# A change to a kernel

A Trainium2 kernel in Tile for eight cores. Each change is traced through the code before it is run; then its result is given, and at the end why.

## The inputs

From the reference program:

~~~python
D_MODEL = 1024
BATCH = 1
SEQ = 512
DEPTH = 2
CHUNK = 64
N_META = 16
N_MIXERS = 2
ATTN_WINDOW = 128
WINDOW_CHUNKS = ATTN_WINDOW // CHUNK
HEAD_DIM = 64
N_Q_HEADS = D_MODEL // HEAD_DIM
N_KV_HEADS = N_Q_HEADS // 4
GQA_GROUP = N_Q_HEADS // N_KV_HEADS
Q_DIM = N_Q_HEADS * HEAD_DIM
KV_DIM = N_KV_HEADS * HEAD_DIM
QKV_DIM = Q_DIM + 2 * KV_DIM
GLA_HEADS = 4
GLA_KEY_DIM = D_MODEL // 2
GLA_VAL_DIM = D_MODEL
GLA_DK = GLA_KEY_DIM // GLA_HEADS
GLA_DV = GLA_VAL_DIM // GLA_HEADS
GLA_GATE_RANK = 16
GLA_TAU = 16.0
GLA_IN_DIM = 2 * GLA_KEY_DIM + 2 * GLA_VAL_DIM + GLA_GATE_RANK
N_GROUPS = 4
EXPERTS_PER_GROUP = 4
N_EXPERTS = N_GROUPS * EXPERTS_PER_GROUP
TOP_K = 2
D_EXPERT = D_MODEL // 4
DEEPNORM_ALPHA = (2 * DEPTH) ** 0.25
DEEPNORM_BETA = (8 * DEPTH) ** -0.25
LN_EPS = 1e-5
RMS_EPS = 1e-6
N_ATTN_LAYERS = (DEPTH + 1) // 2
N_GLA_LAYERS = DEPTH // 2
kernel_name = "hybrid_swa_sink_gla_hier_moe_deepnorm"
_drawn_inputs = setup_float32
def setup_float32(seed: int = 0) -> dict:
    key = jax.random.key(0)
    ks = jax.random.split(key, 24)
    def w(k, shape, fan_in, gain=1.0):
        return jax.random.normal(k, shape, jnp.float32) * (fan_in ** -0.5) * gain
    na, ng = N_ATTN_LAYERS, N_GLA_LAYERS
    return {
        'x': jax.random.normal(ks[0], (BATCH, SEQ, D_MODEL), jnp.float32),
        'meta_tokens': jax.random.normal(ks[1], (N_META, D_MODEL), jnp.float32),
        'attn_w_in': w(ks[2], (na, D_MODEL, QKV_DIM), D_MODEL),
        'attn_sinks': 0.5 * jax.random.normal(ks[3], (na, N_Q_HEADS), jnp.float32),
        'attn_w_out': w(ks[4], (na, Q_DIM, D_MODEL), Q_DIM, DEEPNORM_BETA),
        'gla_w_in': w(ks[5], (ng, D_MODEL, GLA_IN_DIM), D_MODEL),
        'gla_w_gate_up': w(ks[6], (ng, GLA_GATE_RANK, GLA_KEY_DIM), GLA_GATE_RANK),
        'gla_b_gate': 0.1 * jax.random.normal(ks[7], (ng, GLA_KEY_DIM), jnp.float32),
        'gla_norm_g': 1.0 + 0.02 * jax.random.normal(ks[8], (ng, GLA_VAL_DIM), jnp.float32),
        'gla_w_out': w(ks[9], (ng, GLA_VAL_DIM, D_MODEL), GLA_VAL_DIM, DEEPNORM_BETA),
        'moe_w_group': w(ks[10], (DEPTH, D_MODEL, N_GROUPS), D_MODEL),
        'moe_b_group': 0.01 * jax.random.normal(ks[11], (DEPTH, N_GROUPS), jnp.float32),
        'moe_w_router': w(ks[12], (DEPTH, N_GROUPS, D_MODEL, EXPERTS_PER_GROUP), D_MODEL),
        'moe_b_router': 0.01 * jax.random.normal(ks[13], (DEPTH, N_GROUPS, EXPERTS_PER_GROUP), jnp.float32),
        'moe_w_gate': w(ks[14], (DEPTH, N_EXPERTS, D_MODEL, D_EXPERT), D_MODEL),
        'moe_w_up': w(ks[15], (DEPTH, N_EXPERTS, D_MODEL, D_EXPERT), D_MODEL),
        'moe_w_down': w(ks[16], (DEPTH, N_EXPERTS, D_EXPERT, D_MODEL), D_EXPERT, DEEPNORM_BETA),
        'ln_g': 1.0 + 0.02 * jax.random.normal(ks[17], (DEPTH, 2, D_MODEL), jnp.float32),
        'ln_b': 0.02 * jax.random.normal(ks[18], (DEPTH, 2, D_MODEL), jnp.float32),
    }
def setup_float32(seed=0):
    import zlib
    import numpy as np
    out = dict(_drawn_inputs(seed))
    spreads = {}
    factors = {'attn_sinks': 6.341,
     'gla_b_gate': 4.829,
     'gla_norm_g': 8.0,
     'moe_b_group': 5.502,
     'moe_b_router': 8.0}
    for name, (base, spread) in spreads.items():
        noise = np.random.default_rng([zlib.crc32(name.encode()), seed]).standard_normal(out[name].shape)
        drawn = base * np.exp(spread * noise) if base else spread * noise
        out[name] = __import__('jax').numpy.asarray(drawn.astype(out[name].dtype))
    for name, factor in factors.items():
        out[name] = (out[name] * factor).astype(out[name].dtype)
    return out
def setup_inputs():
    return {k: jnp.asarray(v).astype(jnp.bfloat16) for k, v in setup_float32(0).items()}
~~~

## The kernel

This version passes the check below. Parts that the changes do not touch are left out, as marked.

~~~python
import ml_dtypes
import numpy as np
import concourse.bass as bass
from concourse import mybir
F32 = mybir.dt.float32
BF16 = mybir.dt.bfloat16
AF = mybir.ActivationFunctionType
ALU = mybir.AluOpType
AX = mybir.AxisListType
GROUPS = [list(range(8))]
D = 1024
KT = 8
T = 80
NM = 16
C = 20
ALPHA = 4.0 ** 0.25
LN_EPS = 1e-5
RMS_EPS = 1e-6
def input_shard_spec():
    return {}
def _tables():
    own = np.arange(8)[:, None] * 64 + NM + np.arange(64)[None, :]
# ... lines 23 to 38 left out
def kernel(tc, ins, outs):
# ... lines 40 to 45 left out
    with (
        tc.tile_pool(name="wts", bufs=1) as wp,
        tc.tile_pool(name="act", bufs=1) as ap,
        tc.tile_pool(name="ps", bufs=5, space=bass.MemoryType.PSUM) as pp,
        tc.tile_pool(name="psm", bufs=1, space=bass.MemoryType.PSUM) as pm,
        tc.tile_pool(name="psw", bufs=1, space=bass.MemoryType.PSUM) as pw,
        tc.manual_schedule(),
    ):
        def bank(shape, dt=F32):
            return pp.tile(shape, dt, name="bk", tag="bk")
        def mbank(n):
            return pm.tile([T, 512], F32, name="mx", tag=f"mx{n}")
        sync = nc.sync.dma_start
        def run(dense):
            def cols(src, lo, n, name, tag=None):
                w = wp.tile([128, KT, n], BF16, name=name, tag=tag or name)
                sync(out=w[:], in_=src[:, lo:lo + n].rearrange("(k p) n -> p k n", p=128))
                return w
            warm_in = ap.tile([128, 512], BF16, name="warm_in")
            nc.vector.memset(warm_in[:], 0.0)
            warm_out = pw.tile([128, 512], F32, name="warm_out")
            def warm(n):
                for _ in range(n):
                    nc.tensor.matmul(warm_out[:], lhsT=warm_in[:, 0:128], rhs=warm_in[:], start=True, stop=True)
            awi = ins["attn_w_in"][0]
            xm = ap.tile([T, D], BF16, name="xm")
            xp = ap.tile([64, D], BF16, name="xp")
            dist = ap.tile([T, 144], F32, name="dist")
            m0 = ap.tile([128, 2], F32, name="m0")
            cstb = ap.tile([128, 3, 128], BF16, name="cstb")
            sinkb = ap.tile([T, 16], BF16, name="sinkb")
# ... lines 77 to 90 left out
            def load_rows(src, name):
                out = []
                for q in range(4):
                    w = wp.tile([128, 2, D], BF16, name=f"{name}{q}", tag=f"ao{q}")
                    d = sync(out=w[:], in_=src[q * 256:(q + 1) * 256, :].rearrange("(k p) n -> p k n", p=128))
                    out.append(w)
                    if q == 0:
                        first = d
                return out, first
            wAO, _ = load_rows(ins["attn_w_out"][0], "wAO")
            wr = ap.tile([128, 2, 5, 32], BF16, name="wr")
            g8 = ap.tile([128, 2, 2, 8], BF16, name="g8")
            brow = ap.tile([1, 2, 20], BF16, name="brow")
            rows = ap.tile([76, 128], BF16, name="rows")
# ... lines 105 to 116 left out
            ]
            lng_b = [None] * 4
            lnb_b = [None] * 4
            def load_ln(i, inst=None):
                g_ = ap.tile([T, D], BF16, name=f"lng{i}")
                b_ = ap.tile([T, D], BF16, name=f"lnb{i}")
                d = sync(out=g_[:], in_=ins["ln_g"][i // 2, i % 2:i % 2 + 1, :].to_broadcast([T, D]))
                if inst is not None:
                    after([d], inst)
                sync(out=b_[:], in_=ins["ln_b"][i // 2, i % 2:i % 2 + 1, :].to_broadcast([T, D]))
                lng_b[i] = g_
                lnb_b[i] = b_
            wg, wu, wd = {}, {}, {}
            def load_moe(i, inst=None):
# ... lines 131 to 133 left out
                for e in range(2):
                    ts = []
                    for j, (nm, kk) in enumerate((("moe_w_gate", KT), ("moe_w_up", KT), ("moe_w_down", 2))):
                        t = wp.tile([128, kk, 2048 // kk], BF16, name=f"m{i}{e}{j}", tag=f"{pre}{e * 3 + j}")
# ... lines 138 to 146 left out
            alI = ap.tile([128, 128], F32, name="alI")
            nc.gpsimd.tensor_scalar(out=alI[:], in0=cstb[:, 0, :], scalar1=ALPHA, scalar2=None, op0=ALU.mult)
            alH = ap.tile([128, 128], BF16, name="alH")
            nc.gpsimd.tensor_copy(alH[:], alI[:])
            alL = ap.tile([128, 128], BF16, name="alL")
            nc.gpsimd.tensor_tensor(out=alL[:], in0=alI[:], in1=alH[:], op=ALU.subtract)
            for j in (0, 1, 3, 4, 5, 6, 2):
                pool_loads[j]()
            cst = ap.tile([128, 3, 128], F32, name="cst")
            ident = cst[:, 0, :]
            iota1 = ap.tile([T, 16, C], F32, name="iota1")
            ones32 = ap.tile([128, 128], F32, name="ones32")
            onesb = ap.tile([128, 128], BF16, name="onesb")
            sink = ap.tile([T, 16], F32, name="sink")
            def exp_table():
                nc.scalar.preload_act_table_set("natural_log_exp_and_others")
            def silu_table():
                nc.scalar.preload_act_table(AF.Silu)
            eps = ap.tile([128, 2], F32, name="eps")
            nc.vector.memset(eps[:, 0:1], LN_EPS)
            nc.vector.memset(eps[:, 1:2], RMS_EPS)
            gW = ap.tile([128, 2, 5, 8, 4], F32, name="gW")
            rb = ap.tile([T, 2, 2, 20], F32, name="rb")
            lnT = ap.tile([128, 76], F32, name="lnT")
            bW = ap.tile([128, 2, 5, 8, 4], F32, name="bW")
            su = ap.tile([128, 2, 2, 20], F32, name="su")
            def setup_pool():
                nc.gpsimd.memset(ones32[:], 1.0)
                wv = wr[:].rearrange("p i s (k n) -> p i s k n", n=4)
                for i in range(2):
                    gb = g8[:, 0, i, None, :, None].to_broadcast([128, 5, 8, 4])
                    bb = g8[:, 1, i, None, :, None].to_broadcast([128, 5, 8, 4])
                    nc.gpsimd.tensor_tensor(out=gW[:, i], in0=wv[:, i], in1=gb, op=ALU.mult)
                    nc.gpsimd.tensor_tensor(out=bW[:, i], in0=wv[:, i], in1=bb, op=ALU.mult)
                nc.gpsimd.tensor_copy(cst[:], cstb[:])
                nc.gpsimd.memset(onesb[:], 1.0)
                nc.gpsimd.iota(iota1[:], pattern=[[0, 16], [1, C]], base=1, channel_multiplier=0, allow_small_or_imprecise_dtypes=True)
            def setup_dve(i):
                nc.vector.tensor_reduce(out=su[:, i, 0, :].rearrange("p (s n) -> p s n", n=4), in_=gW[:, i].rearrange("p s k n -> p s n k"), axis=AX.X, op=ALU.add)
                nc.vector.tensor_reduce(out=su[:, i, 1, :].rearrange("p (s n) -> p s n", n=4), in_=bW[:, i].rearrange("p s k n -> p s n k"), axis=AX.X, op=ALU.add)
                nc.vector.tensor_tensor(out=su[0:1, i, 1, :], in0=su[0:1, i, 1, :], in1=brow[:, i, :], op=ALU.add)
            def setup_pe(i):
                pb = bank([T, 40])
                nc.tensor.matmul(pb[:], lhsT=ones32[:, 0:T], rhs=su[:, i].rearrange("p c n -> p (c n)"), start=True, stop=True)
                nc.vector.tensor_copy(rb[:, i].rearrange("p c n -> p (c n)"), pb[:])
            def setup_lnT():
                pt = bank([128, 76], BF16)
                nc.tensor.transpose(pt[:], rows[:], identb[0:76, 0:76])
                nc.vector.tensor_copy(lnT[:], pt[:])
            def lg(idx, k):
                return lnT[:, idx * 8 + k:idx * 8 + k + 1]
            def lb(idx, k):
                return lnT[:, 32 + idx * 8 + k:33 + idx * 8 + k]
            def stats(mix):
                st = ap.tile([T, 2, 6], F32, name="ln_st")
                for n in range(2):
                    nc.vector.bn_stats(out=st[:, n, :], in_=mix[n][:])
                mv = ap.tile([T, 2], F32, name="ln_mv")
                nc.vector.bn_aggr(out=mv[:], in_=st[:])
                rs = ap.tile([T, 1], F32, name="ln_rs")
                return mv
            def rstd(mv):
                rs = ap.tile([T, 1], F32, name="ln_rs")
                nc.scalar.activation(out=rs[:], in_=mv[:, 1:2], func=AF.Ln, bias=eps[0:T, 0:1])
                nc.scalar.activation(out=rs[:], in_=rs[:], func=AF.Exp, scale=-0.5)
                return rs
            def neg_mean(mv, rs):
                nmr = ap.tile([T, 1], F32, name="ln_nmr")
                nc.vector.scalar_tensor_tensor(out=nmr[:], in0=mv[:, 0:1], scalar=-1.0, in1=rs[:], op0=ALU.mult, op1=ALU.mult)
                return nmr
            def copy_r(mix, order=(0, 1)):
                r = ap.tile([T, D], F32, name="ln_r")
                for n in order:
                    nc.scalar.copy(r[:, n * 512:(n + 1) * 512], mix[n][:])
                return r
            def xhat(r, mv, rs, nmr):
                x = ap.tile([T, D], BF16, name="xhb")
                nc.vector.tensor_scalar(out=x[:, 0:640], in0=r[:, 0:640], scalar1=mv[:, 0:1], scalar2=rs[:], op0=ALU.subtract, op1=ALU.mult)
                nc.scalar.activation(out=x[:, 640:1024], in_=r[:, 640:1024], func=AF.Identity, scale=rs[:], bias=nmr[:])
                return x
            def half(n):
                return slice(n * 512, (n + 1) * 512)
            def center(idx, src, dst, mv, n):
                nc.vector.scalar_tensor_tensor(out=dst[:, half(n)], in0=src, scalar=mv[:, 0:1], in1=lng_b[idx][:, half(n)], op0=ALU.subtract, op1=ALU.mult)
            def scale_add(idx, u, rs, out, s):
                nc.vector.scalar_tensor_tensor(out=out[:, s], in0=u[:, s], scalar=rs[:], in1=lnb_b[idx][:, s], op0=ALU.mult, op1=ALU.add)
            ovn = ap.tile([T, 16], F32, name="ovn")
            ovc = ap.tile([T, 2], F32, name="ovc")
            ovp = []
            opened = []
            ovi = ap.tile([1, 1], mybir.dt.int32, name="ovi")
            def residual(mix, h, n):
                if True:
                    nc.tensor.matmul(mix[n][:], lhsT=alI[0:T, 0:T], rhs=h[:, n * 512:(n + 1) * 512], start=True, stop=False)
            def combine_scale(mp, lgt, gm, t8, emf, sel):
                ngm = mp.tile([T, 2], F32, name="ngm")
                nc.vector.tensor_scalar_mul(ngm[:, 0:1], gm[:], -1.0)
                nc.vector.tensor_scalar_mul(ngm[:, 1:2], t8[:, 0:1], -1.0)
                eg = mp.tile([T, 4], F32, name="eg")
                gs = mp.tile([T, 1], F32, name="gs")
                nc.scalar.activation(out=eg[:], in_=lgt[:, 0:4], func=AF.Exp, bias=ngm[:, 0:1], accum_out=gs[:])
                ee = mp.tile([T, 16], F32, name="ee")
                nc.scalar.activation(out=ee[:], in_=emf, func=AF.Exp, bias=ngm[:, 1:2])
                e2 = mp.tile([T, 1], F32, name="e2")
                nc.scalar.activation(out=e2[:], in_=t8[:, 1:2], func=AF.Exp, bias=ngm[:, 1:2])
                silu_table()
                den = mp.tile([T, 1], F32, name="den")
                nc.vector.scalar_tensor_tensor(out=den[:], in0=e2[:], scalar=1.0, in1=gs[:], op0=ALU.add, op1=ALU.mult)
                nc.vector.reciprocal(den[:], den[:])
                wt = mp.tile([T, 16], F32, name="wt")
                nc.vector.scalar_tensor_tensor(out=wt[:], in0=ee[:], scalar=den[:], in1=sel[:], op0=ALU.mult, op1=ALU.mult)
                return wt
            def write_h1(idx, u, hout):
                nc.gpsimd.tensor_tensor(out=hout[:, 512:1024], in0=u[:, 512:1024], in1=lnb_b[idx][:, 512:1024], op=ALU.add)
            def every_expert(i, mp, xb, lgt, gm, t8, emf, sel, hout):
                wt = combine_scale(mp, lgt, gm, t8, emf, sel)
                nc.vector.tensor_scalar(out=wt[:], in0=wt[:], scalar1=1.0 / ALPHA, scalar2=None, op0=ALU.mult)
                po = bank([128, KT, T], BF16)
                for k in range(KT):
                    nc.tensor.transpose(po[:, k, :], xb[:, k * 128:(k + 1) * 128], identb[0:T, 0:T])
                xo = mp.tile([128, KT, T], BF16, name="xo")
                nc.vector.tensor_copy(xo[:], po[:])
                so = mp.tile([128, 2, T], F32, name="so")
                ho = mp.tile([128, 2, T], BF16, name="ho")
                with tc.For_i(0, 16, 1) as x:
                    ws = []
                    for j, (nm, kk) in enumerate((("moe_w_gate", KT), ("moe_w_up", KT), ("moe_w_down", 2))):
                        t = wp.tile([128, kk, 2048 // kk], BF16, name=f"o{i}{j}", tag=f"t{j}")
                        sync(out=t[:], in_=ins[nm][i, bass.ds(x, 1), :, :].rearrange("o (k p) f -> p (o k) f", p=128))
                        ws.append(t)
                    pgo = bank([128, 2, T])
                    puo = bank([128, 2, T])
                    for w, p in ((ws[0], pgo), (ws[1], puo)):
                        for ft in range(2):
                            for k in range(KT):
                                nc.tensor.matmul(p[:, ft, :], lhsT=w[:, k, ft * 128:(ft + 1) * 128], rhs=xo[:, k, :], start=(k == 0), stop=(k == KT - 1))
                    nc.scalar.activation(out=so[:], in_=pgo[:], func=AF.Silu)
                    nc.vector.tensor_tensor(out=ho[:], in0=so[:], in1=puo[:], op=ALU.mult)
                    for n in range(2):
                        py = bank([T, 512])
                        for ft in range(2):
                            nc.tensor.matmul(py[:], lhsT=ho[:, ft, :], rhs=ws[2][:, ft, half(n)], start=(ft == 0), stop=(ft == 1))
                        nc.vector.scalar_tensor_tensor(out=hout[:, half(n)], in0=py[:], scalar=wt[:, bass.ds(x, 1)], in1=hout[:, half(n)], op0=ALU.mult, op1=ALU.add)
                exp_table()
                if i == 0:
                    setup_dve(1)
                    setup_pe(1)
                    setup_lnT()
                    m = mark()
                    load_gla1(m)
                    gv0_half(1, m)
                    load_gla2(m)
                out = [mbank(0), mbank(1)]
                for n in range(2):
                    nc.tensor.matmul(out[n][:], lhsT=alI[0:T, 0:T], rhs=hout[:, half(n)], start=True, stop=True)
                return out
            def moe(i, mix, hout, after_dispatch, after_return, later=()):
                idx = 2 * i
                with tc.tile_pool(name=f"moe{i}", bufs=1, reuse_waits="tile") as mp:
                    r = copy_r(mix)
                    mv = stats(mix)
                    warm(2)
                    if i == 0:
                        setup_pe(0)
                    xt = mp.tile([128, KT, T], F32, name="xt")
                    u = mp.tile([T, D], F32, name="u")
                    rv = r[:].rearrange("t (p k) -> t p k", k=8)
                    for q in range(2):
                        pb = bank([128, 4, T])
                        for k in range(4):
                            nc.tensor.transpose(pb[:, k, :], rv[:, :, q * 4 + k], ident[0:T, 0:T])
                        if q == 1:
                            rs = rstd(mv)
                        nc.scalar.copy(xt[:, q * 4:q * 4 + 4, :], pb[:])
                    warm(2)
                    center(idx, r[:, 0:512], u, mv, 0)
                    pl = bank([T, 20])
                    for k in range(KT):
                        nc.tensor.matmul(pl[:].rearrange("p (s n) -> p s n", n=4), lhsT=xt[:, k, :], rhs=gW[:, i, :, k, :], start=(k == 0), stop=(k == KT - 1))
                    warm(5)
                    nmr = neg_mean(mv, rs)
                    nc.scalar.activation(out=u[:, 512:1024], in_=r[:, 512:1024], func=AF.Identity, scale=rs[:], bias=nmr[:])
                    xb = ap.tile([T, D], BF16, name="xhb")
                    nc.gpsimd.tensor_tensor(out=u[:, 512:1024], in0=u[:, 512:1024], in1=lng_b[idx][:, 512:1024], op=ALU.mult)
                    nc.gpsimd.tensor_tensor(out=xb[:, 512:1024], in0=u[:, 512:1024], in1=lnb_b[idx][:, 512:1024], op=ALU.add)
                    c1 = mp.tile([T, 20], F32, name="c1")
                    nc.vector.scalar_tensor_tensor(out=c1[:], in0=rb[:, i, 0, :], scalar=nmr[:], in1=rb[:, i, 1, :], op0=ALU.mult, op1=ALU.add)
                    scale_add(idx, u, rs, xb, half(0))
                    lgt = mp.tile([T, 20], F32, name="lgt")
                    nc.vector.scalar_tensor_tensor(out=lgt[:], in0=pl[:], scalar=rs[:], in1=c1[:], op0=ALU.mult, op1=ALU.add)
                    gm = mp.tile([T, 1], F32, name="gm")
                    nc.vector.tensor_reduce(out=gm[:], in_=lgt[:, 0:4], axis=AX.X, op=ALU.max)
                    pen = mp.tile([T, 4], F32, name="pen")
                    nc.vector.tensor_scalar(out=pen[:], in0=lgt[:, 0:4], scalar1=gm[:], scalar2=1.0, op0=ALU.is_ge, op1=ALU.subtract)
                    em = mp.tile([T, 4, 4], F32, name="em")
                    nc.vector.scalar_tensor_tensor(out=em[:], in0=pen[:, :, None].to_broadcast([T, 4, 4]), scalar=1e30, in1=lgt[:, 4:20].rearrange("p (g e) -> p g e", g=4), op0=ALU.mult, op1=ALU.add)
                    emf = em[:].rearrange("p g e -> p (g e)")
                    t8 = mp.tile([T, 8], F32, name="t8")
                    nc.vector.max(out=t8[:], in_=emf)
                    sel = mp.tile([T, 16], BF16, name="sel")
                    nc.vector.tensor_scalar(out=sel[:], in0=emf, scalar1=t8[:, 1:2], scalar2=m0[0:T, 1:2], op0=ALU.is_ge, op1=ALU.mult)
                    if dense:
                        scale_add(idx, u, rs, hout, half(0))
                        write_h1(idx, u, hout)
                        return every_expert(i, mp, xb, lgt, gm, t8, emf, sel, hout)
                    pq = bank([T, 16])
                    nc.tensor.matmul(pq[:], lhsT=ustrict, rhs=sel[:], start=True, stop=True)
                    warm(3)
                    posm = mp.tile([T, 16], F32, name="posm")
                    nc.vector.scalar_tensor_tensor(out=posm[:], in0=pq[:], scalar=1.0, in1=sel[:], op0=ALU.add, op1=ALU.mult)
                    dsp = mp.tile([T, 2, 8, C], BF16, name="dsp")
                    iv = iota1[:].rearrange("p (s e) c -> p e s c", e=2)
# ... lines 359 to 361 left out
                    snd = [mp.tile([128, 8, KT * C], BF16, name=f"snd{e}") for e in range(2)]
                    rcv = [mp.tile([128, 8, KT * C], BF16, name=f"rcv{i}{e}") for e in range(2)]
                    snv = [t[:].rearrange("p s (k c) -> p k s c", c=C) for t in snd]
                    rcv_v = [t[:].rearrange("p s (k c) -> p s k c", c=C) for t in rcv]
                    for e in range(2):
                        for j, (lo, hi) in enumerate(((0, 3), (3, 6), (6, 8))):
                            pg = bank([128, 3, 8 * C])
                            for k in range(lo, hi):
                                nc.tensor.matmul(pg[:, k - lo, :], lhsT=xb[:, k * 128:(k + 1) * 128], rhs=dsp[:, e].rearrange("p s c -> p (s c)"), start=True, stop=True)
                            src = pg[:, 0:hi - lo, :].rearrange("p k (s c) -> p k s c", c=C)
                            if (e + j) % 2 == 0:
                                nc.scalar.copy(snv[e][:, lo:hi], src)
                            else:
                                nc.vector.tensor_copy(snv[e][:, lo:hi], src)
                    out = [None, mbank(1)]
                    with tc.collective(replica_groups=GROUPS, shared_outs=[t[:] for t in rcv], sems=2) as cc:
                        write_h1(idx, u, hout)
                        residual(out, hout, 1)
                        incs = [cc.remote_dma_broadcast_einops(rcv[e][:], snd[e][:], remote_sem=cc.sems[e], rearrange="R p S f -> S p R f") for e in range(2)]
                        after_dispatch(mark())
                        for e in range(2):
                            cc.wait_inc(cc.sems[e], incs[e], acquire=[rcv[e][:]])
                    wt = combine_scale(mp, lgt, gm, t8, emf, sel)
                    wv = wt[:].rearrange("p (s e) -> p e s", e=2)
                    dq = mp.tile([T, 2, 128], BF16, name="dq")
                    dq2 = mp.tile([T, 2, 32], BF16, name="dq2")
                    for e in range(2):
                        nc.vector.tensor_tensor(out=dq[:, e].rearrange("p (s c) -> p s c", s=8), in0=dsp[:, e, :, 0:16], in1=wv[:, e, :, None].to_broadcast([T, 8, 16]), op=ALU.mult)
                        nc.vector.tensor_tensor(out=dq2[:, e].rearrange("p (s c) -> p s c", s=8), in0=dsp[:, e, :, 16:C], in1=wv[:, e, :, None].to_broadcast([T, 8, C - 16]), op=ALU.mult)
                    scale_add(idx, u, rs, hout, half(0))
                    nc.vector.tensor_scalar(out=ovn[:], in0=posm[:], scalar1=C + 0.5, scalar2=None, op0=ALU.is_gt)
                    nc.vector.tensor_reduce(out=ovc[:, i:i + 1], in_=ovn[:], axis=AX.X, op=ALU.add)
                    warm(3)
                    def combine_weights():
                        pt = bank([128, 3, T], BF16)
                        for e in range(2):
                            nc.tensor.transpose(pt[:, e, :], dq[:, e, :], identb[0:T, 0:T])
                        nc.tensor.transpose(pt[0:64, 2, :], dq2[:].rearrange("p e c -> p (e c)"), identb[0:T, 0:T])
                        dwT = mp.tile([128, 3, T], BF16, name="dwT")
                        nc.vector.tensor_copy(dwT[:, 0:2, :], pt[:, 0:2, :])
                        nc.vector.tensor_copy(dwT[0:64, 2, :], pt[0:64, 2, :])
                        return dwT
                    y1 = mp.tile([128, 2, D], BF16, name="y1")
                    y2 = mp.tile([64, D + 2 * i], BF16, name="y2")
                    z1 = mp.tile([128, 2, D], BF16, name=f"z1{i}")
                    z2 = mp.tile([64, D + 2 * i], BF16, name=f"z2{i}")
                    has = [mp.tile([128, 2, 128], BF16, name=f"ha{e}") for e in range(2)]
                    hcs = [mp.tile([128, 2, 32], BF16, name=f"hc{e}") for e in range(2)]
                    def hidden(e, ft):
                        ha, hc = has[e], hcs[e]
                        pgt = bank([128, 8, C])
                        put = bank([128, 8, C])
                        for w, p in ((wg[i, e], pgt), (wu[i, e], put)):
                            for k in range(KT):
                                nc.tensor.matmul(p[:], lhsT=w[:, k, ft * 128:(ft + 1) * 128], rhs=rcv_v[e][:, :, k, :], start=(k == 0), stop=(k == KT - 1))
                        sg = mp.tile([128, 8, C], F32, name="sg", bufs=2)
                        nc.scalar.activation(out=sg[:], in_=pgt[:], func=AF.Silu)
                        nc.vector.tensor_tensor(out=ha[:, ft].rearrange("p (s c) -> p s c", s=8), in0=sg[:, :, 0:16], in1=put[:, :, 0:16], op=ALU.mult)
                        nc.vector.tensor_tensor(out=hc[:, ft].rearrange("p (s c) -> p s c", s=8), in0=sg[:, :, 16:C], in1=put[:, :, 16:C], op=ALU.mult)
                    def down_few(n):
                        pb = bank([64, 512])
                        for ft in range(2):
                            for e in range(2):
                                o = slice(e * 32, e * 32 + 32)
                                nc.tensor.matmul(pb[o, :], lhsT=hcs[e][:, ft], rhs=wd[i, e][:, ft, half(n)], start=(ft == 0), stop=(ft == 1))
                        nc.scalar.copy(y2[:, half(n)], pb[:])
                    def down(e, n, split=False):
                        pa = pm.tile([128, 512], F32, name="mx", tag="mx0") if (e, n) in ((0, 0), (1, 0)) else bank([128, 512])
                        for ft in range(2):
                            nc.tensor.matmul(pa[:], lhsT=has[e][:, ft], rhs=wd[i, e][:, ft, half(n)], start=(ft == 0), stop=(ft == 1))
                        nc.vector.tensor_copy(y1[:, e, half(n)], pa[:])
                    hidden(0, 0)
                    dwT = combine_weights()
# ... lines 435 to 456 left out
                    if True:
# ... lines 458 to 462 left out
                        for e in range(2):
                            o = slice(e * 32, e * 32 + 32)
                            incs.append(cc.remote_dma_broadcast_einops(z2[o, :], y2[o, :], remote_sem=cc.sems[2], rearrange=pat, sizes={"a": 4}))
                        after_return(mark())
# ... lines 467 to 471 left out
                    out[0] = mbank(0)
                    residual(out, hout, 0)
                    for n in range(2):
                        nc.tensor.matmul(out[n][:], lhsT=dwT[:, 0, :], rhs=z1[:, 0, n * 512:(n + 1) * 512], start=False, stop=False)
                    for n in range(2):
                        s = slice(n * 512, (n + 1) * 512)
                        nc.tensor.matmul(out[n][:], lhsT=dwT[:, 1, :], rhs=z1[:, 1, s], start=False, stop=False)
                    for n in range(2):
                        s = slice(n * 512, (n + 1) * 512)
                        nc.tensor.matmul(out[n][:], lhsT=dwT[0:64, 2, :], rhs=z2[:, s], start=False, stop=True)
                    if i == 1:
# ... lines 483 to 486 left out
            marks = ap.tile([1, 8], F32, name="marks")
            nmark = [0]
            def mark():
                nmark[0] += 1
                return nc.gpsimd.memset(marks[:, nmark[0]:nmark[0] + 1], 0.0)
            def after(dmas, inst):
                for d in dmas:
                    tc.add_manual_dep(d.ins, inst.ins.name, mybir.DependencyInfo(mybir.DependencyClass.Sync, mybir.DependencyReason.DATA), reason="bulk load behind the exchange")
            attn_cm = tc.tile_pool(name="attn", bufs=1, reuse_waits="tile")
            at = attn_cm.__enter__()
            exp_table()
            warm(9)
            nc.vector.tensor_copy(sink[:], sinkb[:])
            xT = at.tile([128, KT, 144], BF16, name="xT")
            v = at.tile([72, 2, 4, 65], BF16, name="v")
# ... lines 502 to 518 left out
            bias = at.tile([T, 16, 144], F32, name="bias")
            def make_bias(lo, hi):
                for h in range(lo, hi):
                    nc.vector.tensor_scalar(out=bias[:, h, :], in0=dist[:], scalar1=-slopes[h], scalar2=None, op0=ALU.mult)
            make_bias(0, 8)
            setup_pool()
            for j in range(7, 11):
                pool_loads[j]()
            kT = at.tile([128, 4, 144], BF16, name="kT")
            for j in range(2):
# ... lines 529 to 531 left out
                for b in range(2):
                    src = pk[b * 64:b * 64 + 64, :]
                    for o in (0, 64):
                        if j == 0:
                            nc.vector.tensor_copy(kT[o:o + 64, 2 * j + b, :], src)
                        else:
                            nc.scalar.copy(kT[o:o + 64, 2 * j + b, :], src)
            pv = bank([72, 2, 4, 64])
            for b in range(2):
# ... lines 541 to 544 left out
            prob = at.tile([T, 16, 144], BF16, name="prob")
            mx = at.tile([T, 16], F32, name="mx")
            negm = at.tile([T, 16], F32, name="negm")
            es = at.tile([T, 16], F32, name="es")
            rden = at.tile([T, 16], F32, name="rden")
            pT = at.tile([72, 16, 2, T], BF16, name="pT")
            osb = at.tile([T, 16, 64], BF16, name="osb")
            oT = at.tile([128, KT, T], BF16, name="oT")
            qTs = {}
            def queries(q):
                pq = bank([128, 2, T])
                for m in range(2):
                    for k in range(KT):
                        nc.tensor.matmul(pq[:, m, :], lhsT=wQ[q][:, k, m * 128:(m + 1) * 128], rhs=xT[:, k, 0:T], start=(k == 0), stop=(k == KT - 1))
                qTs[q] = at.tile([128, 2, T], BF16, name="qT", bufs=3)
                nc.scalar.activation(out=qTs[q][:], in_=pq[:], func=AF.Copy, scale=0.125)
            sbs = {}
            def scores(q):
                sb = at.tile([T, 4, 144], F32, name="sb", bufs=2)
                for half in range(2):
                    ps = bank([T, 2, 144])
                    o = slice(half * 64, half * 64 + 64)
                    for jj in range(2):
                        nc.tensor.matmul(ps[:, jj, :], lhsT=qTs[q][o, jj, :], rhs=kT[o, q, :], start=True, stop=True)
                    for jj in range(2):
                        h = q * 4 + half + 2 * jj
                        nc.vector.tensor_tensor_reduce(out=sb[:, half + 2 * jj, :], in0=ps[:, jj, :], in1=bias[:, h, :], scale=1.0, scalar=sink[:, h:h + 1], op0=ALU.add, op1=ALU.max, accum_out=mx[:, h:h + 1])
                sbs[q] = sb
            def soften(q):
                gs = slice(q * 4, q * 4 + 4)
                sb = sbs[q]
                nc.vector.tensor_scalar_mul(negm[:, gs], mx[:, gs], -1.0)
                for hh in range(4):
                    h = q * 4 + hh
                    nc.scalar.activation(out=prob[:, h, :], in_=sb[:, hh, :], func=AF.Exp, bias=negm[:, h:h + 1])
                nc.vector.tensor_tensor(out=es[:, gs], in0=sink[:, gs], in1=negm[:, gs], op=ALU.add)
                nc.scalar.activation(out=es[:, gs], in_=es[:, gs], func=AF.Exp)
            def flip(q, both=False, act=False):
                for j in range(2):
                    pb = bank([72, 2, 2, T], BF16)
                    for hh in range(2):
                        for b in range(2):
                            nc.tensor.transpose(pb[:, hh, b, :], prob[:, q * 4 + 2 * j + hh, b * 72:(b + 1) * 72], identb[0:T, 0:T])
                    dst = pT[:, q * 4 + 2 * j:q * 4 + 2 * j + 2]
                    if (j == 0 or both) and not act:
                        nc.vector.tensor_copy(dst, pb[:])
                    else:
                        nc.scalar.copy(dst, pb[:])
            def values(q):
                po = bank([T, 4, 65])
                for hh in range(4):
                    for b in range(2):
                        nc.tensor.matmul(po[:, hh, :], lhsT=pT[:, q * 4 + hh, b, :], rhs=v[:, b, q, :], start=(b == 0), stop=(b == 1))
                gs = slice(q * 4, q * 4 + 4)
                nc.vector.tensor_tensor(out=rden[:, gs], in0=es[:, gs], in1=po[:, :, 64], op=ALU.add)
                nc.vector.reciprocal(rden[:, gs], rden[:, gs])
                nc.vector.tensor_tensor(out=osb[:, gs, :], in0=po[:, :, 0:64], in1=rden[:, gs, None].to_broadcast([T, 4, 64]), op=ALU.mult)
            mix = [mbank(0), mbank(1)]
            def turn(q):
                pb = bank([128, 2, T], BF16)
                ov = osb[:].rearrange("p h d -> p (h d)")
                for j in range(2):
                    k = q * 2 + j
                    nc.tensor.transpose(pb[:, j, :], ov[:, k * 128:(k + 1) * 128], identb[0:T, 0:T])
                nc.vector.tensor_copy(oT[:, q * 2:q * 2 + 2], pb[:])
            def project(q):
                for n in range(2):
                    for j in range(2):
                        nc.tensor.matmul(mix[n][:], lhsT=oT[:, q * 2 + j, :], rhs=wAO[q][:, j, n * 512:(n + 1) * 512], start=False, stop=(q == 3 and j == 1))
# ... lines 614 to 621 left out
            scores(1)
            warm(2)
            queries(2)
            soften(1)
            flip(0)
            scores(2)
            warm(2)
            queries(3)
            soften(2)
            values(0)
            flip(1)
            scores(3)
            warm(2)
            soften(3)
            turn(0)
            values(1)
            warm(3)
            flip(2, both=True)
            project(0)
# ... lines 641 to 653 left out
            def gated_cols(lo, n, name, inst):
                w = wp.tile([128, KT, n], BF16, name=name, tag=name)
                d = sync(out=w[:], in_=giw[:, lo:lo + n].rearrange("(k p) n -> p k n", p=128))
                after([d], inst)
                gw[name] = w
            w_gu = ap.tile([17, 512], BF16, name="w_gu")
            def load_gla1(inst):
                gated_cols(3072, 16, "gl", inst)
                sync(out=w_gu[0:16, :], in_=ins["gla_w_gate_up"][0])
                sync(out=w_gu[16:17, :], in_=ins["gla_b_gate"][:, :])
                gated_cols(512, 512, "gk", inst)
                gv0_half(0, inst)
            def gv0_half(j, inst):
                if j == 0:
                    gw["gv0"] = wp.tile([128, KT, 512], BF16, name="gv0", tag="gv0")
                d = sync(out=gw["gv0"][:, 4 * j:4 * j + 4, :], in_=giw[j * 512:(j + 1) * 512, 1024:1536].rearrange("(k p) n -> p k n", p=128))
                after([d], inst)
            def load_gla2(inst):
                gated_cols(1536, 512, "gv1", inst)
                gated_cols(0, 512, "gq", inst)
                gated_cols(2048, 512, "gr0", inst)
                gated_cols(2560, 512, "gr1", inst)
                load_go(0)
            def load_go(q, inst=None):
                w = wp.tile([128, 2, D], BF16, name=f"wGO{q}", tag=f"ao{q}")
                d = sync(out=w[:], in_=ins["gla_w_out"][0, q * 256:(q + 1) * 256, :].rearrange("(k p) n -> p k n", p=128))
                if inst is not None:
                    after([d], inst)
                gw[f"go{q}"] = w
            def load_gla3(inst):
                load_go(1, inst)
                load_go(2, inst)
            def load_gla4(inst):
                load_go(3, inst)
                load_ln(2, inst)
                load_moe(1)
                load_ln(3)
            h1 = ap.tile([T, D], F32, name="h1")
            msr32 = ap.tile([128, 8, 66], F32, name="msr")
            stg = ap.tile([128, 8, 128], BF16, name="stg")
# ... lines 694 to 698 left out
            r = copy_r(y, (1, 0))
            mv = stats(y)
            rs = rstd(mv)
            nmr = neg_mean(mv, rs)
            xb = xhat(r, mv, rs, nmr)
            warm(15)
            gla_cm = tc.tile_pool(name="gla", bufs=1, reuse_waits="tile")
            gp = gla_cm.__enter__()
            hT = gp.tile([128, KT, T], BF16, name="hT")
            pbs = [bank([128, 5, T], BF16), bank([128, 3, T], BF16)]
            for k in range(KT):
                nc.tensor.transpose(pbs[k // 5][:, k % 5, :], xb[:, k * 128:(k + 1) * 128], identb[0:T, 0:T])
            warm(3)
            for k in range(5):
                nc.vector.tensor_scalar(out=hT[:, k, :], in0=pbs[0][:, k, :], scalar1=lg(1, k), scalar2=lb(1, k), op0=ALU.mult, op1=ALU.add)
            for k in range(5, KT):
                nc.scalar.activation(out=hT[:, k, :], in_=pbs[1][:, k - 5, :], func=AF.Identity, scale=lg(1, k), bias=lb(1, k))
            gl = gp.tile([17, 2, T], BF16, name="gl")
            nc.gpsimd.memset(gl[:, 0, :], 1.0)
            smask = gp.tile([128, 4, T], F32, name="smask")
# ... lines 719 to 722 left out
            def proj_T(w, n):
                p = bank([128, n, T])
                for h in range(n):
                    for k in range(KT):
                        nc.tensor.matmul(p[:, h, :], lhsT=w[:, k, h * 128:(h + 1) * 128], rhs=hT[:, k, :], start=(k == 0), stop=(k == KT - 1))
                return p
# ... lines 729 to 731 left out
            nc.vector.tensor_copy(gl[0:16, 0, :], pgl[:])
            nc.vector.tensor_tensor(out=gl[0:16, 1, :], in0=pgl[:], in1=gl[0:16, 0, :], op=ALU.subtract)
            pk = bank([128, 4, T])
            def keys(h):
                for k in range(KT):
                    nc.tensor.matmul(pk[:, h, :], lhsT=gw["gk"][:, k, h * 128:(h + 1) * 128], rhs=hT[:, k, :], start=(k == 0), stop=(k == KT - 1))
# ... lines 738 to 742 left out
            za = gp.tile([128, 4, T], F32, name="za")
            nc.scalar.activation(out=za[:], in_=pz[:], func=AF.Abs)
            nc.scalar.activation(out=za[:], in_=za[:], func=AF.Exp, scale=-1.0)
            nc.scalar.activation(out=za[:], in_=za[:], func=AF.Ln, bias=1.0)
            for h in range(1, 4):
                keys(h)
            vt = gp.tile([T, D], BF16, name="vt")
            vT = gp.tile([128, 8, T], BF16, name="vT")
            pv0 = proj_T(gw["gv0"], 4)
            nc.scalar.copy(vT[:, 0:4, :], pv0[:])
            la = gp.tile([128, 4, T], F32, name="la")
            nc.vector.scalar_tensor_tensor(out=la[:], in0=pz[:], scalar=0.0, in1=za[:], op0=ALU.min, op1=ALU.subtract)
            bc = gp.tile([128, 4, T], F32, name="bc")
            fl = "p h t -> p (h t)"
            nc.vector.tensor_tensor_scan(out=bc[:].rearrange(fl), data0=smask[:].rearrange(fl), data1=la[:].rearrange(fl), initial=0.0, op0=ALU.mult, op1=ALU.add)
            einv = gp.tile([128, 4, T], F32, name="einv")
            nc.scalar.activation(out=einv[:], in_=bc[:], func=AF.Exp, scale=-1.0 / 16)
            msg32 = gp.tile([128, 8, 66], F32, name="msg")
            msg = msg32[:].bitcast(BF16)
            msr = msr32[:].bitcast(BF16)
            nc.gpsimd.memset(msg32[:, :, 65], 0.0)
            dl = gp.tile([128, 4], F32, name="dl")
            nc.scalar.activation(out=dl[:], in_=bc[:, :, T - 1], func=AF.Exp, scale=1.0 / 16)
            nc.gpsimd.tensor_copy(msg32[:, :, 64].rearrange("p (h s) -> p h s", h=4), dl[:, :, None].to_broadcast([128, 4, 2]))
            kib = gp.tile([128, 4, T], BF16, name="kib")
# ... lines 768 to 778 left out
            fv = "t a b -> t (a b)"
            nc.scalar.activation(out=vt[:, 0:512], in_=pvt[0][:].rearrange(fv), func=AF.Copy, scale=m0[0:T, 1:2])
            keT = gp.tile([T, 4, 128], BF16, name="keT")
            nc.vector.tensor_copy(keT[:], pke[:])
            nc.scalar.activation(out=vt[:, 512:1024], in_=pvt[1][:].rearrange(fv), func=AF.Copy, scale=m0[0:T, 1:2])
            def state(h):
                pS = bank([128, 2, 128])
                nc.tensor.matmul(pS[:], lhsT=keT[:, h, :], rhs=vt[:, h * 256:(h + 1) * 256], start=True, stop=True)
                if h % 2 == 0:
                    nc.vector.tensor_scalar(out=msg[:, 2 * h:2 * h + 2, 0:128], in0=pS[:], scalar1=dl[:, h:h + 1], scalar2=None, op0=ALU.mult)
                else:
                    nc.scalar.activation(out=msg[:, 2 * h:2 * h + 2, 0:128], in_=pS[:], func=AF.Copy, scale=dl[:, h:h + 1])
            state(0)
            state(1)
            state(2)
            state(3)
            edec = gp.tile([128, 4, T], F32, name="edec")
            nc.scalar.activation(out=edec[:], in_=bc[:], func=AF.Exp, scale=1.0 / 16)
            silu_table()
            inc = cc_hops.remote_dma_broadcast_einops(msr32[:], msg32[:], remote_sem=cc_hops.sems[sem0], rearrange="R p S f -> S p R f")
# ... lines 799 to 801 left out
            qd = gp.tile([128, 4, T], BF16, name="qd")
# ... lines 803 to 806 left out
            stt = gp.tile([128, 8, 128], F32, name="stt")
            stb = gp.tile([128, 8, 128], BF16, name="stb")
            nc.gpsimd.memset(stb[:, 0, :], 0.0)
            nc.scalar.copy(stb[:, 1, :], msr[:, 0, 0:128])
            for j in range(1, 7):
                for o in (0, 64):
                    prev = stt[:, j, o:o + 64] if j > 1 else msr[:, 0, o:o + 64]
                    dst = stt if j < 6 else stb
                    nc.vector.scalar_tensor_tensor(out=dst[:, j + 1, o:o + 64], in0=prev, scalar=msr32[:, j, 64:65], in1=msr[:, j, o:o + 64], op0=ALU.mult, op1=ALU.add)
                if j < 6:
                    nc.scalar.copy(stb[:, j + 1, :], stt[:, j + 1, :])
            aT = gp.tile([T, 4, T], BF16, name="aT")
# ... lines 819 to 823 left out
            gate = gp.tile([128, 8, T], F32, name="gate")
            for n in range(2):
                pr = proj_T(gw[f"gr{n}"], 4)
                nc.scalar.activation(out=gate[:, n * 4:n * 4 + 4, :], in_=pr[:], func=AF.Silu)
                nc.vector.tensor_tensor(out=gate[:, n * 4:n * 4 + 4, :], in0=gate[:, n * 4:n * 4 + 4, :], in1=lnT[:, 64 + n * 4:68 + n * 4, None].to_broadcast([128, 4, T]), op=ALU.mult)
            exp_table()
            mix2 = [mbank(0), mbank(1)]
            for k in range(KT):
                o = mix2[k // 4][:, (k % 4) * 128:(k % 4 + 1) * 128]
                nc.tensor.matmul(o, lhsT=hT[:, k, :], rhs=alH[:], start=(k % 4 == 0), stop=False)
                nc.tensor.matmul(o, lhsT=hT[:, k, :], rhs=alL[:], start=False, stop=False)
            warm(3)
            sq = gp.tile([128, 4, 2, T], BF16, name="sq")
            u0 = gp.tile([128, 4, 2, T], F32, name="u0")
            og = gp.tile([128, 4, 2, T], BF16, name="og")
            ms = gp.tile([128, 4, T], F32, name="ms")
            gv = gate[:].rearrange("p (h j) t -> p h j t", j=2)
            def heads(h):
                po = bank([128, 2, T])
                for j in range(2):
                    nc.tensor.matmul(po[:, j, :], lhsT=vt[:, h * 256 + j * 128:h * 256 + (j + 1) * 128], rhs=aT[:, h, :], start=True, stop=False)
                    nc.tensor.matmul(po[:, j, :], lhsT=stg[:, 2 * h + j, :], rhs=qd[:, h, :], start=False, stop=True)
                nc.scalar.activation(out=sq[:, h], in_=po[:], func=AF.Square)
                nc.vector.tensor_tensor(out=u0[:, h], in0=po[:], in1=gv[:, h], op=ALU.mult)
            def normed(h):
                pss = bank([128, T])
                for j in range(2):
                    nc.tensor.matmul(pss[:], lhsT=onesb[:], rhs=sq[:, h, j, :], start=(j == 0), stop=(j == 1))
                nc.scalar.activation(out=ms[:, h, :], in_=pss[:], func=AF.Ln, scale=1.0 / 256, bias=eps[:, 1:2])
                nc.scalar.activation(out=ms[:, h, :], in_=ms[:, h, :], func=AF.Exp, scale=-0.5)
                nc.vector.tensor_tensor(out=og[:, h], in0=u0[:, h], in1=ms[:, h, None, :].to_broadcast([128, 2, T]), op=ALU.mult)
            def outward(n, h):
                for k in (2 * h, 2 * h + 1):
                    nc.tensor.matmul(mix2[n][:], lhsT=og[:, h, k % 2, :], rhs=gw[f"go{h}"][:, k % 2, half(n)], start=False, stop=(k == KT - 1))
# ... lines 858 to 873 left out
            h3 = ap.tile([T, D], F32, name="h1")
# ... lines 875 to 877 left out
            fin_cm = tc.tile_pool(name="finp", bufs=1, reuse_waits="tile")
            fp = fin_cm.__enter__()
            fin = fp.tile([T, D], BF16, name="fin")
            u = fp.tile([T, D], F32, name="u")
# ... lines 882 to 888 left out
            if not dense:
                ovf = ap.tile([1, 1], F32, name="ovf")
                nc.vector.tensor_reduce(out=ovf[:], in_=ovp[0][:], axis=AX.X, op=ALU.add)
                nc.vector.tensor_copy(ovi[:], ovf[:])
            allo = [fp.tile([64, 8, 256], BF16, name=f"allo{n}") for n in range(4)]
# ... lines 894 to 905 left out
~~~

## The check

Each version is built for the chip and then run in the instruction-level simulator with its race detector on. The run must end, and the outputs must be finite and agree with the reference within bounds. A version can fail by a data race, a semaphore race, a deadlock, NaN or inf, wrong values, a read of memory that it has not written, or a refusal by the build. The simulator fills memory that was never written with NaN and refuses most reads of bytes that still belong to an earlier tile. Tile gives a tile its slot at its first write; tiles of one tag take their slots in the order in which the code first writes them, while other ready work may be reordered; a deadlock over slots is found when the kernel is built. The race detector takes semaphore waits and drains, with what follows from them, as order. Queue order serves between TensorE's matmuls and transposes, except in the row-tile case below; on another engine it does not order a compute instruction's write after an earlier compute instruction's read, whatever the distance. It also counts as data races, when nothing orders them, two engines on one PSUM bank and 32-partition quadrant, reads included; two matmuls from different row tiles of one tiling mode into one bank and quadrant; and two Pool instructions in which different Q7 cores both read or both write the same 16 partitions, the cores being counted from each operand's start partition. A wait on an engine's compute instruction covers its earlier compute instructions. Most reads of SBUF or PSUM bytes last written under another tensor's name are refused, padding included.

## Change 1, to the kernel above

~~~diff
--- before.py
+++ after.py
@@ -10,6 +10,7 @@
 GROUPS = [list(range(8))]
 D = 1024
 KT = 8
+SPL = 576
 T = 80
 NM = 16
 C = 20
@@ -226,8 +227,6 @@
                 return x
             def half(n):
                 return slice(n * 512, (n + 1) * 512)
-            def center(idx, src, dst, mv, n):
-                nc.vector.scalar_tensor_tensor(out=dst[:, half(n)], in0=src, scalar=mv[:, 0:1], in1=lng_b[idx][:, half(n)], op0=ALU.subtract, op1=ALU.mult)
             def scale_add(idx, u, rs, out, s):
                 nc.vector.scalar_tensor_tensor(out=out[:, s], in0=u[:, s], scalar=rs[:], in1=lnb_b[idx][:, s], op0=ALU.mult, op1=ALU.add)
             ovn = ap.tile([T, 16], F32, name="ovn")
@@ -257,7 +256,7 @@
                 nc.vector.scalar_tensor_tensor(out=wt[:], in0=ee[:], scalar=den[:], in1=sel[:], op0=ALU.mult, op1=ALU.mult)
                 return wt
             def write_h1(idx, u, hout):
-                nc.gpsimd.tensor_tensor(out=hout[:, 512:1024], in0=u[:, 512:1024], in1=lnb_b[idx][:, 512:1024], op=ALU.add)
+                nc.gpsimd.tensor_tensor(out=hout[:, SPL:D], in0=u[:, SPL:D], in1=lnb_b[idx][:, SPL:D], op=ALU.add)
             def every_expert(i, mp, xb, lgt, gm, t8, emf, sel, hout):
                 wt = combine_scale(mp, lgt, gm, t8, emf, sel)
                 nc.vector.tensor_scalar(out=wt[:], in0=wt[:], scalar1=1.0 / ALPHA, scalar2=None, op0=ALU.mult)
@@ -315,23 +314,22 @@
                         pb = bank([128, 4, T])
                         for k in range(4):
                             nc.tensor.transpose(pb[:, k, :], rv[:, :, q * 4 + k], ident[0:T, 0:T])
-                        if q == 1:
-                            rs = rstd(mv)
                         nc.scalar.copy(xt[:, q * 4:q * 4 + 4, :], pb[:])
-                    warm(2)
-                    center(idx, r[:, 0:512], u, mv, 0)
+                    rs = rstd(mv)
+                    warm(1)
+                    nc.vector.scalar_tensor_tensor(out=u[:, 0:SPL], in0=r[:, 0:SPL], scalar=mv[:, 0:1], in1=lng_b[idx][:, 0:SPL], op0=ALU.subtract, op1=ALU.mult)
+                    nmr = neg_mean(mv, rs)
                     pl = bank([T, 20])
                     for k in range(KT):
                         nc.tensor.matmul(pl[:].rearrange("p (s n) -> p s n", n=4), lhsT=xt[:, k, :], rhs=gW[:, i, :, k, :], start=(k == 0), stop=(k == KT - 1))
                     warm(5)
-                    nmr = neg_mean(mv, rs)
-                    nc.scalar.activation(out=u[:, 512:1024], in_=r[:, 512:1024], func=AF.Identity, scale=rs[:], bias=nmr[:])
+                    nc.scalar.activation(out=u[:, SPL:D], in_=r[:, SPL:D], func=AF.Identity, scale=rs[:], bias=nmr[:])
                     xb = ap.tile([T, D], BF16, name="xhb")
-                    nc.gpsimd.tensor_tensor(out=u[:, 512:1024], in0=u[:, 512:1024], in1=lng_b[idx][:, 512:1024], op=ALU.mult)
-                    nc.gpsimd.tensor_tensor(out=xb[:, 512:1024], in0=u[:, 512:1024], in1=lnb_b[idx][:, 512:1024], op=ALU.add)
+                    nc.gpsimd.tensor_tensor(out=u[:, SPL:D], in0=u[:, SPL:D], in1=lng_b[idx][:, SPL:D], op=ALU.mult)
+                    nc.gpsimd.tensor_tensor(out=xb[:, SPL:D], in0=u[:, SPL:D], in1=lnb_b[idx][:, SPL:D], op=ALU.add)
                     c1 = mp.tile([T, 20], F32, name="c1")
                     nc.vector.scalar_tensor_tensor(out=c1[:], in0=rb[:, i, 0, :], scalar=nmr[:], in1=rb[:, i, 1, :], op0=ALU.mult, op1=ALU.add)
-                    scale_add(idx, u, rs, xb, half(0))
+                    scale_add(idx, u, rs, xb, slice(0, SPL // 2))
                     lgt = mp.tile([T, 20], F32, name="lgt")
                     nc.vector.scalar_tensor_tensor(out=lgt[:], in0=pl[:], scalar=rs[:], in1=c1[:], op0=ALU.mult, op1=ALU.add)
                     gm = mp.tile([T, 1], F32, name="gm")
@@ -345,8 +343,9 @@
                     nc.vector.max(out=t8[:], in_=emf)
                     sel = mp.tile([T, 16], BF16, name="sel")
                     nc.vector.tensor_scalar(out=sel[:], in0=emf, scalar1=t8[:, 1:2], scalar2=m0[0:T, 1:2], op0=ALU.is_ge, op1=ALU.mult)
+                    scale_add(idx, u, rs, xb, slice(SPL // 2, SPL))
                     if dense:
-                        scale_add(idx, u, rs, hout, half(0))
+                        scale_add(idx, u, rs, hout, slice(0, SPL))
                         write_h1(idx, u, hout)
                         return every_expert(i, mp, xb, lgt, gm, t8, emf, sel, hout)
                     pq = bank([T, 16])
@@ -376,6 +375,7 @@
                     out = [None, mbank(1)]
                     with tc.collective(replica_groups=GROUPS, shared_outs=[t[:] for t in rcv], sems=2) as cc:
                         write_h1(idx, u, hout)
+                        scale_add(idx, u, rs, hout, slice(512, SPL))
                         residual(out, hout, 1)
                         incs = [cc.remote_dma_broadcast_einops(rcv[e][:], snd[e][:], remote_sem=cc.sems[e], rearrange="R p S f -> S p R f") for e in range(2)]
                         after_dispatch(mark())
~~~

### Trace

1. The diff, in order.
 - `SPL = 576` is a new module constant.
 - `center` is deleted.
 - `write_h1` (Pool) covers columns `SPL:D` of `hout`, `u`, `lnb_b` instead of 512:1024.
 - In `moe`, `rstd(mv)` moves from inside the q=1 trip to after both `xt` copies; `warm(2)` becomes `warm(1)`; an inline centering writes `u[:, 0:SPL]`; `neg_mean` moves ahead of the router matmuls.
 - The Identity activation, Pool multiply and Pool add cover `SPL:D`.
 - `xb[:, 0:512]` becomes two pieces, 0:288 and, after `sel`, 288:576.
 - The dense branch writes `hout` 0:576.
 - Inside the first collective, a DVE `scale_add` of `hout[:, 512:576]` is added.
 - No semaphore, tag or tile shape changes, so no space sum is needed.

2. Deleted name. Does anything still call `center`? The printed call in `moe` is replaced inline. `scale_add` and `half` stay defined. The final layer norm fills its own `u = fp.tile([T, D], F32, name="u")` in left-out lines (882 to 888), so whether they call `center` is not visible. A surviving call would stop the trace with a name error. No printed line makes such a call, so this remains a small residual doubt, not a finding.

3. `rstd` move. Previously ACT ran copy q=0, Ln, Exp, copy q=1; now it runs copy, copy, Ln, Exp. Ln reads `mv[:, 1:2]`, written by `bn_aggr` in `stats(mix)` before the loop. `rs` is bound before `neg_mean(mv, rs)`, before the Identity activation and before every `scale_add`. `ln_rs` has one slot in `ap`. The extra `rs` tile made inside `stats` is never written, so it takes no slot. Could the order form a cycle? DVE centering needs `r`, `mv` and `lng_b`; `nmr` then needs `rs` from ACT; ACT needs the PE transposes, which need only `r` (by `copy_r`) and `ident`. Nothing on that path waits for the centering or for `nmr`. It closes.

4. `neg_mean` ahead of the matmuls. `nmr` is read by the Identity activation as bias and by `c1`, both later. `pl` takes the next "bk" bank in the same order relative to the two `pb` banks, since the first writes of these three tiles (the transposes, then the router matmul) keep their order. DVE waiting earlier for `rs` delays it, but the matmuls need only `xt` and `gW`, neither made by the delayed DVE work. `warm(1)` removes one matmul into `warm_out`, a bank with no printed reader; no other instruction depends on the count.

5. The `u` columns. DVE writes 0:576 as (r - mean)*g. ACT writes 576:1024 as r*rs + nmr, 448 columns, then Pool multiplies these by `lng_b` in place. Total 576 + 448 = 1024, without gap or overlap. Is the convention kept at the boundary? The low part lacks rs and must go through `scale_add`; the high part includes rs and needs only `lnb_b` added. Column 575 gets rs in `scale_add`, column 576 got it from ACT. In `xb`: DVE pieces 0:288 and 288:576, Pool 576:1024; complete and each by the right formula.

6. `xb` timing. The second piece comes after `sel`, before `if dense:`. In the sparse path, the first printed reader is `lhsT=xb[:, k * 128:(k + 1) * 128]`. For k=0 it reads 0:128 (first piece), k=2 reads 256:384 (both pieces), k=4 reads 512:640 (second piece and Pool), k=7 reads 896:1024 (Pool). All are issued later in the code than every writer, and Tile derives the waits from recorded accesses. In the dense path `every_expert` transposes the same columns after the second piece. The slot of tag "xhb" is still first written by the Pool add, as before. Later DVE writes are to other bytes of that tile.

7. `hout`, sparse path. `write_h1` now leaves 512:576 unwritten; `residual(out, hout, 1)` reads `h[:, 512:1024]`. Is the gap filled in time? The line between them, `scale_add(idx, u, rs, hout, slice(512, SPL))`, writes exactly 512:576, from `u` 512:576 (unscaled) and `rs`. The read therefore has two producers, Pool and DVE, both earlier in the code, and the matmul gets a wait on each. Afterwards the retained `scale_add(idx, u, rs, hout, half(0))` writes 0:512, before `residual(out, hout, 0)`. No column is written twice: 0:512, 512:576, 576:1024. Had the added line stood after the residual, unwritten bytes would have been read; it stands before.

8. Could DVE work inside the collective block stall it? The new instruction needs `u`, `rs`, `lnb_b` and the `hout` slot, all produced before the block. It waits on neither `cc.sems` nor `rcv`. The block already holds Pool work and a PE matmul. `remote_dma_broadcast_einops` depends on `snd`, finished by copies earlier on ACT and DVE. So no wait leads back to the remote arrival.

9. Second layer. `h3` reuses the name "h1" with one slot in `ap`. Which write claims it? In the sparse path the first write in `moe` is still `write_h1`, then the new DVE write; in the dense path the DVE `scale_add` is first, as before. Release of the old `h1` hangs on its readers, among them the printed residual matmuls of layer 0, issued earlier. For i=1, `u` and `xt` come from a new `moe1` pool; their writers are as in layer 0. `rs` and `nmr` are rewritten by that layer's own calls after the earlier readers, with Tile tracking write-after-read.

10. Dense path values. `scale_add(..., hout, slice(0, SPL))` and `write_h1` give 0:576 and 576:1024, complete before `every_expert` accumulates into `half(0)` and `half(1)`. The half at 512:1024 then has two earlier writers, DVE and Pool, and both precede the loop in code.

11. Legality. The centering operands `r`, `u` and `lng_b` are SBUF tiles of T=80 rows starting at partition 0, so the hang the Trainium skill describes for two SBUF inputs starting in different quadrants does not arise. Column starts: 288 in bf16 is byte 576, and 576 in fp32 is byte 2304, both multiples of the element size, as the Trainium skill's operand alignment rule asks. Pool touches SBUF only. For the Q7 cores, all Pool operands here start at partition 0, so each core keeps its own 16 partitions through the multiply, the add and `write_h1`. DVE and Pool write adjacent but disjoint bytes of `u`, `xb` and `hout`, none in PSUM.

12. Weighing. No printed line gives a certain fault. The riskiest new access is the residual's read of `hout[:, 512:576]`, closed by the `scale_add` placed directly before `residual(out, hout, 1)`. The remaining doubt is an unseen caller of `center` in the final normalisation, which would surface as a build failure. The forecast is a pass.

Verdict before the run: it passes the check (chance of passing: 88 in 100).

### Result

The version passed the check.

## Why change 1 passed

A near version read memory that it had not written, or went out of bounds:

~~~text
concourse.bass_interp.WorkerFailure: Worker process crashed during simulation: 1 (exit code 1), 2 (exit code 1), 3 (exit code 1), 4 (exit code 1), 5 (exit code 1), 6 (exit code 1), 7 (exit code 1), 8 (exit code 1)
Worker 1 raised RuntimeError: Attempt to read data for sbuf tensor h1_614 (id: 74) accessed memory that's partially uninitialized
(The other workers' errors are in this exception's `raised`, and on stderr.)
~~~

From that version to this one:

~~~diff
--- before.py
+++ after.py
@@ -376,4 +376,5 @@
                     with tc.collective(replica_groups=GROUPS, shared_outs=[t[:] for t in rcv], sems=2) as cc:
                         write_h1(idx, u, hout)
+                        scale_add(idx, u, rs, hout, slice(512, SPL))
                         residual(out, hout, 1)
                         incs = [cc.remote_dma_broadcast_einops(rcv[e][:], snd[e][:], remote_sem=cc.sems[e], rearrange="R p S f -> S p R f") for e in range(2)]
@@ -388,5 +389,5 @@
                         nc.vector.tensor_tensor(out=dq[:, e].rearrange("p (s c) -> p s c", s=8), in0=dsp[:, e, :, 0:16], in1=wv[:, e, :, None].to_broadcast([T, 8, 16]), op=ALU.mult)
                         nc.vector.tensor_tensor(out=dq2[:, e].rearrange("p (s c) -> p s c", s=8), in0=dsp[:, e, :, 16:C], in1=wv[:, e, :, None].to_broadcast([T, 8, C - 16]), op=ALU.mult)
-                    scale_add(idx, u, rs, hout, slice(0, SPL))
+                    scale_add(idx, u, rs, hout, half(0))
                     nc.vector.tensor_scalar(out=ovn[:], in0=posm[:], scalar1=C + 0.5, scalar2=None, op0=ALU.is_gt)
                     nc.vector.tensor_reduce(out=ovc[:, i:i + 1], in_=ovn[:], axis=AX.X, op=ALU.add)
~~~

The place most easily broken is columns 512:576 of `hout`. Moving the Pool share of `write_h1` from 512 to `SPL` (576) takes 64 columns away from the only writer that ran before `residual(out, hout, 1)`. That matmul takes `h[:, n * 512:(n + 1) * 512]` with n=1, so it reads 512:1024.

The line `scale_add(idx, u, rs, hout, slice(512, SPL))` stands between the two and writes exactly the missing 64 columns on VectorE, from `u` columns that still lack `rs`. Tile derives the matmul's wait from accesses recorded earlier in the code, so both producers are covered. The later `half(0)` write supplies 0:512 before `residual(out, hout, 0)`.

The near version lacked that line and wrote `slice(0, SPL)` only after the collective block, behind the residual in the code. The residual then read 512:576 unwritten, and the simulator stopped on tensor `h1_614`, "partially uninitialized"; the message does not name the reader, but this matmul is the only printed reader of those columns that stands ahead of their write in the near version, and the two differing lines move that write in front of it. The deciding rule, that most reads need an earlier write of every byte they cover, comes from the check and the message.

The other splits join at 576 without a gap: `u` and `xb` each get 0:576 from VectorE and 576:1024 from ScalarE and Pool, or from Pool.

On a chip. No chip run of this version is shown, and a pass in the simulator leaves that open.

The trace in hindsight. The forecast was right. Step 7 decided it: it asked whether 512:576 is filled before the residual reads 512:1024, found the added line, and said that placing it after the residual would leave unwritten bytes to be read, which is what the near version's message shows.

The counts hold: 576 + 448 = 1024, `xb` pieces 0:288, 288:576 and 576:1024, `hout` pieces 0:512, 512:576 and 576:1024.

Step 2 left open a caller of `center` in left-out lines; the pass shows that none was reached in the build that ran. Step 9's slot order for `h1` rests on printed lines; its left-out final part is settled only as far as this run went.

To carry over. When a column split between two engines moves, list every reader of the tile that still uses the old boundary, and check that the columns that changed owner are written, in code order, before each such reader.
